# A change to a kernel

A Trainium2 kernel in Tile for eight cores. Each change is traced through the code before it is run; then its result is given, and at the end why.

## The inputs

From the reference program:

~~~python
D_MODEL = 1024
BATCH = 1
SEQ = 512
DEPTH = 2
N_META = 16
EPS = 1e-6
A_HEADS = 4
A_WIDTH = D_MODEL
A_HEAD_DIM = A_WIDTH // A_HEADS
A_CHUNK = 64
B_WIDTH = D_MODEL
B_BLOCKS = 8
B_BLOCK_DIM = B_WIDTH // B_BLOCKS
B_CONV = 4
LRU_C = 8.0
C_HEADS = D_MODEL // 128
C_QK_DIM = D_MODEL // (2 * C_HEADS)
C_V_DIM = 2 * C_QK_DIM
ROT_DIM = C_QK_DIM // 4
ROPE_THETA = 500000.0
Q_BLOCK = 128
D_FF = 4 * D_MODEL
N_AB = (DEPTH + 1) // 2
N_C = DEPTH // 2
AB_SPLITS = [A_WIDTH, A_WIDTH, A_WIDTH, A_WIDTH, A_HEADS, A_HEADS, B_WIDTH, B_WIDTH]
AB_IN = sum(AB_SPLITS)
C_SPLITS = [C_HEADS * 2 * C_QK_DIM, C_HEADS * 2 * C_QK_DIM, C_HEADS * C_V_DIM]
C_IN = sum(C_SPLITS)
kernel_name = "hybrid_mlstm_rglru_diffattn_trunk"
~~~

The reference program's inputs, by name, type and shape, before any split over the cores:

~~~text
x: bfloat16 [1, 512, 1024]
meta_tokens: bfloat16 [16, 1024]
norm_mix: bfloat16 [2, 1024]
norm_mlp: bfloat16 [2, 1024]
norm_final: bfloat16 [1024]
ab_w_in: bfloat16 [1, 1024, 6152]
ab_if_bias: bfloat16 [1, 8]
mlstm_norm: bfloat16 [1, 1024]
lru_conv_w: bfloat16 [1, 4, 1024]
lru_conv_b: bfloat16 [1, 1024]
lru_w_r: bfloat16 [1, 8, 128, 128]
lru_b_r: bfloat16 [1, 1024]
lru_w_i: bfloat16 [1, 8, 128, 128]
lru_b_i: bfloat16 [1, 1024]
lru_lambda: bfloat16 [1, 1024]
ab_w_out: bfloat16 [1, 2048, 1024]
c_w_in: bfloat16 [1, 1024, 3072]
c_lambda: bfloat16 [1, 4, 64]
c_subln: bfloat16 [1, 128]
c_w_out: bfloat16 [1, 1024, 1024]
mlp_w1: bfloat16 [2, 1024, 4096]
mlp_w2: bfloat16 [2, 4096, 1024]
~~~

## The kernel

This version passes the check below. Parts that the changes do not touch are left out, as marked.

~~~python
import contextlib
import math
import ml_dtypes
import numpy as np
import concourse.bass as bass
from concourse import mybir
G8 = [list(range(8))]
BF = mybir.dt.bfloat16
F32 = mybir.dt.float32
ACT = mybir.ActivationFunctionType
ALU = mybir.AluOpType
AX = mybir.AxisListType
T = 528
NM = 16
HT = 264
QW = 272
HS = (256, 272)
HW = 136
CS = (256, 128, 144)
CO = (0, 256, 384)
SEQ = 512
D = 1024
KT = 8
EPS = 1e-6
LAM_INIT = 0.8 - 0.6 * math.exp(-0.3 * 1)
NEG = -1e30
# ... lines 27 to 79 left out
def kernel(tc, ins, outs):
# ... lines 81 to 83 left out
    V, S, PE, GP, SP = nc.vector, nc.scalar, nc.tensor, nc.gpsimd, nc.sync
# ... lines 85 to 87 left out
    with contextlib.ExitStack() as stk:
# ... lines 89 to 93 left out
        def W(shape, name, dt=BF):
            return wp.tile(shape, dt, name=name)
        def A(shape, name, dt=F32, tag=None):
            return ap.tile(shape, dt, name=name, tag=tag or name)
        def Hh(n, name, tag=None):
            return [hp_.tile([128, m], F32, name=f"{name}{p}", tag=f"{tag or name}{p}") for p, m in enumerate(n)]
# ... lines 100 to 102 left out
        def load_cols(name, off, n, src=win):
            t = W([128, KT, n], name)
            SP.dma_start(out=t[:], in_=src[0, :, bass.ds(off, n)].rearrange("(k p) c -> p k c", p=128))
            return t
        xr = [A([128, D], f"xr{i}", BF) for i in range(5)]
        SP.dma_start(out=xr[0][0:NM, :], in_=ins["meta_tokens"][:, :])
# ... lines 109 to 116 left out
        S.dma_start(out=grow[:], in_=ins["norm_mix"][0, :].rearrange("(k p) -> k p", p=128))
        ifb = W([128, 8], "ifb")
        GP.dma_start(out=ifb[:], in_=ins["ab_if_bias"][0:1, :].partition_broadcast(128).squeeze(1))
        GP.dma_start(out=prow[0:4, :], in_=ins["lru_conv_w"][0, :, :])
        for r_, src in ((4, ins["lru_conv_b"][0:1, :]), (5, ins["lru_b_r"][0:1, :]), (6, ins["lru_b_i"][0:1, :]),
                        (7, ins["lru_lambda"][0:1, :])):
            GP.dma_start(out=prow[r_:r_ + 1, :], in_=src)
        GP.dma_start(out=prow[8:10, :], in_=ins["mlstm_norm"][0, :].rearrange("(k p) -> k p", p=128))
        GP.dma_start(out=prow[10:12, :], in_=ins["norm_mlp"][:, :])
        GP.dma_start(out=prow[12:13, :], in_=ins["norm_mix"][1:2, bass.ds(pid * 128, 128)])
        GP.dma_start(out=prow[13:14, :], in_=ins["c_subln"][0:1, :])
        gfb = W([128, 128], "gfb")
        GP.dma_start(out=gfb[:], in_=ins["norm_final"][:].unsqueeze(0).partition_broadcast(128).squeeze(1))
        lvb = W([128, 256], "lvb")
        GP.dma_start(out=lvb[:], in_=ins["c_lambda"][0:1].rearrange("o a b -> o (a b)").partition_broadcast(128).squeeze(1))
        wg = load_cols("wg", 4096, 8)
        wxb = load_cols("wxb", 4104 + pid * 128, 128)
# ... lines 134 to 190 left out
        epsc = W([128, 1], "epsc", F32)
        V.memset(epsc[:], EPS)
        def mm(ps, pairs):
            n = len(pairs)
            for i, (l, r) in enumerate(pairs):
                PE.matmul(ps, lhsT=l, rhs=r, start=(i == 0), stop=(i == n - 1))
        def rpow(o, i, e=-0.5):
            S.activation(o, i, ACT.Ln, bias=epsc[0:o.shape[0], :])
            S.activation(o, o, ACT.Exp, scale=e)
        def rsq(o, i):
            S.activation(o, i, ACT.Abs_reciprocal_sqrt, bias=epsc[0:o.shape[0], :])
        mps = contextlib.ExitStack()
        psum = mps.enter_context(tc.psum_pool(name="ps0", bufs=4))
        def P2():
            return psum.tile([128, 2, 512], F32, name="ps")
        def both(w_):
            ps = P2()
            for p in range(2):
                mm(ps[:, p, 0:HT], [(w_(k), hnT[:, k, HT * p:HT * p + HT]) for k in range(KT)])
            return ps
        def own(w_):
            ps = P2()
            for c in range(2):
                mm(ps[:, c, 0:QW], [(w_[:, k, 128 * c:128 * c + 128], hnq[:, k, :]) for k in range(KT)])
            return ps
        def h2v(t):
            return t.rearrange("p (a b) -> p a b", a=2)
        c0 = math.sqrt(2.0 / math.pi)
        KN = [128, 128, 128, 128, 16]
        ET = mybir.EngineType
# ... lines 221 to 225 left out
        def warm0(n):
            for _ in range(n):
                PE.matmul(wps[:, 0, :], lhsT=ones[:], rhs=wsrc[:], start=True, stop=True)
        gT = A([128, KT, 1], "gT", BF)
        hnT = A([128, KT, T], "hnT", BF)
# ... lines 231 to 234 left out
        pp = psum.tile([128, 2, 1024], BF, name="ps")
# ... lines 236 to 240 left out
        def rows(i):
            n = KN[i]
            junk = rp.tile([128, D], BF, name="junk")
            sts[i] = rp.tile([128, 2], F32, name="st", bufs=5)
            if i == 2:
                V.scalar_tensor_tensor(out=junk[0:n, :], in0=xr[i][0:n, :], scalar=1.0 / D, in1=xr[i][0:n, :], op0=ALU.mult, op1=ALU.mult,
                                       accum_out=sts[i][0:n, 0:1])
            else:
                S.activation(junk[0:n, :], xr[i][0:n, :], ACT.Square, scale=1.0 / 32, accum_out=sts[i][0:n, 0:1])
            rpow(sts[i][0:n, 1:2], sts[i][0:n, 0:1])
        def turn_rows(i):
            n = KN[i]
            hr = rp.tile([128, D], BF, name="hr")
            V.tensor_scalar_mul(hr[0:n, :], xr[i][0:n, :], sts[i][0:n, 1:2])
            tps[i] = psum.tile([128, KT, 256], BF, name="ps")
            for k in range(KT):
                PE.transpose(tps[i][:, k, 0:n], hr[0:n, 128 * k:128 * k + 128], ident[0:n, 0:n])
        def put_rows(i):
            n = KN[i]
            m = 4 if i == 3 else KT
            V.tensor_mul(hnT[:, 0:m, 128 * i:128 * i + n], tps[i][:, 0:m, 0:n], gT[:, 0:m].to_broadcast([128, m, n]))
            for k in range(m, KT):
                S.activation(hnT[:, k, 128 * i:128 * i + n], tps[i][:, k, 0:n], ACT.Copy, scale=gTf[:, k:k + 1])
        wgr = W([128, KT, 2, 64], "wgr")
        ibf = W([128, 1], "ibf", F32)
        for g in range(2):
            GP.tensor_copy(wgr[:, :, g, :], wg[:, :, bass.ds(head + 4 * g, 1)].to_broadcast([128, KT, 64]))
        rows(0)
        rows(1)
# ... lines 270 to 282 left out
        def gates(p):
            mm(gps[:, p, 0:HT], [(wgr[:, k, :, :].rearrange("p a b -> p (a b)"), hnT[:, k, HT * p:HT * p + HT]) for k in range(KT)])
# ... lines 285 to 290 left out
        pp = psum.tile([128, 2, 1024], BF, name="ps")
        PE.transpose(pp[:, 0, 0:14], prow[:, :], ident[0:14, 0:14])
        for g in range(2):
            GP.tensor_copy(ibf[64 * g:64 * g + 64, :], ifb[64 * g:64 * g + 64, bass.ds(head + 4 * g, 1)])
        lp = W([128, 2, 64], "lp", F32)
        lv4 = lvb[:].rearrange("p (a b) -> p a b", a=4)
        GP.tensor_mul(lp[:], lv4[:, 0:4:2, :], lv4[:, 1:4:2, :])
        V.tensor_copy(hnq[:], hnT[:, :, bass.ds(par * 256, QW)])
        V.tensor_copy(pf[:], pp[:, 0, 0:14])
        xps = both(lambda k: wxb[:, k, :])
        F = A([128, T], "F")
        Gt = A([128, T], "Gt")
        M = A([128, T], "M")
        zmin = A([128, T], "zmin")
        lnv = A([128, T], "lnv")
        lo, hi = slice(0, 64), slice(64, 128)
        S.activation(h2v(lnv[hi, :]), gps[hi, :, 0:HT], ACT.Abs, bias=ibf[hi, :])
        S.activation(lnv[hi, :], lnv[hi, :], ACT.Exp, scale=-1.0)
        S.activation(lnv[hi, :], lnv[hi, :], ACT.Ln, bias=1.0)
        S.copy(h2v(xbp[:, 3:3 + T]), xps[:, :, 0:HT])
        V.tensor_scalar(out=h2v(zmin[hi, :]), in0=gps[hi, :, 0:HT], scalar1=ibf[hi, :], scalar2=0.0, op0=ALU.add, op1=ALU.min)
        diag = W([128, 4, 128], "diag")
        for jj in range(4):
            V.tensor_scalar_mul(diag[:, jj, :], ident[:], pf[:, CW + jj:CW + jj + 1])
        V.tensor_tensor_scan(F[hi, :], zmin[hi, :], lnv[hi, :], 0.0, ALU.add, ALU.subtract)
        for r_ in (lo, hi):
            V.scalar_tensor_tensor(out=h2v(Gt[r_, :]), in0=gps[lo, :, 0:HT], scalar=ibf[lo, :], in1=h2v(F[hi, :]), op0=ALU.add, op1=ALU.subtract)
        nbg = W([128, 2], "nbg", F32)
        V.tensor_scalar_mul(nbg[:], pf[:, BR:BI + 1], 0.5)
        sp_t = W([128, 4], "sp_t", F32)
        S.activation(sp_t[:, 0:1], pf[:, LM:LM + 1], ACT.Abs)
        S.activation(sp_t[:, 1:2], sp_t[:, 0:1], ACT.Exp, scale=-1.0)
        S.activation(sp_t[:, 2:3], sp_t[:, 1:2], ACT.Ln, bias=1.0)
        sub_s = W([128, 1], "sub_s", F32)
        ls = W([128, 2], "ls", F32)
        le = W([128, 2], "le", F32)
        for j in range(2):
            S.activation(lp[:, j, :], lp[:, j, :], ACT.Copy, accum_out=ls[:, j:j + 1])
        S.activation(le[:], ls[:], ACT.Exp)
        V.tensor_scalar(out=sp_t[:, 3:4], in0=pf[:, LM:LM + 1], scalar1=-1.0, scalar2=0.0, op0=ALU.mult, op1=ALU.max)
        sp4 = W([128, 2], "sp4", F32)
# ... lines 332 to 351 left out
        ops = own(wo)
        S.activation(tho[:], ops[:, :, 0:QW], ACT.Tanh, scale=0.5)
        V.tensor_scalar(out=gg[:], in0=gg[:], scalar1=0.044715 * c0, scalar2=c0, op0=ALU.mult, op1=ALU.add)
        V.tensor_mul(gg[:], gg[:], gx[:])
        V.tensor_scalar_add(h2v(xc[:]), cps[:, :, 0:HT], pf[:, CB:CB + 1])
# ... lines 357 to 361 left out
        for ps, w_ in ((rps, wr), (ips, wi)):
            for p in range(2):
                PE.matmul(ps[:, p, 0:HT], lhsT=w_[:], rhs=xcb[:, HT * p:HT * p + HT], start=True, stop=True)
        Ti = A([128, T], "Ti")
        Tr = A([128, T], "Tr")
# ... lines 367 to 371 left out
        vv = A([128, 5, 256], "vv", BF)
        S.activation(h2v(Tr[:]), rps[:, :, 0:HT], ACT.Tanh, scale=0.5, bias=nbg[:, 0:1])
        S.activation(h2v(Ti[:]), ips[:, :, 0:HT], ACT.Tanh, scale=0.5, bias=nbg[:, 1:2])
        S.activation(ga[:], Tr[:], ACT.Exp, scale=sp4[:, 1:2], bias=sp4[:, 1:2])
        S.activation(T2[:], Tr[:], ACT.Tanh, scale=sp4[:, 0:1], bias=sp4[:, 0:1])
        S.activation(a2[:], ga[:], ACT.Square)
        S.activation(gg[:], gg[:], ACT.Tanh)
# ... lines 379 to 383 left out
        def decay(i):
            n = KN[i]
            V.scalar_tensor_tensor(out=ar[0:n, i, :], in0=nmq[0:n, :], scalar=gcol[0:n, i:i + 1], in1=cap[0:n, i, :], op0=ALU.add, op1=ALU.min)
        for i in range(5):
            n = KN[i]
            jk = rp.tile([128, 128], F32, name="jk")
            V.scalar_tensor_tensor(out=jk[0:n, 0:n], in0=Gt[0:n, 128 * i:128 * i + n], scalar=1.0, in1=ident[0:n, 0:n],
                                   op0=ALU.mult, op1=ALU.mult, accum_out=gcol[0:n, i:i + 1])
        decay(0)
        V.scalar_tensor_tensor(out=xc[:], in0=Ti[:], scalar=1.0, in1=xc[:], op0=ALU.add, op1=ALU.mult)
        decay(1)
        V.scalar_tensor_tensor(out=a2[:], in0=a2[:], scalar=1.0, in1=T2[:], op0=ALU.add, op1=ALU.mult)
        V.scalar_tensor_tensor(out=gg[:], in0=gg[:], scalar=1.0, in1=gx[:], op0=ALU.add, op1=ALU.mult)
        S.copy(h2v(kT[:, 0, :]), kps[0][:, :, 0:HT])
        S.activation(a2[:], a2[:], ACT.Ln, scale=1.0 / 16)
        S.activation(a2[:], a2[:], ACT.Exp, scale=0.5)
        for i in range(2, 5):
            decay(i)
# ... lines 402 to 404 left out
        hs = A([128, T], "hs")
        V.tensor_tensor_scan(hs[:], ga[:], a2[:], 0.0, ALU.mult, ALU.add)
        yb = A([128, T], "yb", BF)
        V.tensor_mul(yb[:], hs[:], gg[:])
# ... lines 409 to 412 left out
        first = contextlib.ExitStack()
        cc = first.enter_context(tc.collective(replica_groups=G8, shared_outs=[t[:] for t in ya_all + [yb_all] + n1b[0] + n1b[1]], sems=8))
        if True:
            inc = cc.remote_dma_broadcast_einops(yb_all[:], yb[:], remote_sem=cc.sems[2], repeat="R p f -> S p R f")
            cc.wait_inc(cc.sems[2], inc, acquire=[yb_all[:]])
            Dm = A([128, 5, QW], "Dm", BF)
            qps = own(wq)
            S.copy(h2v(kT[:, 1, :]), kps[1][:, :, 0:HT])
            S.copy(qT[:], qps[:, :, 0:QW])
            S.activation(Dm[:, 0:4, :], ar[:, 0:4, :], ACT.Exp)
            S.activation(Dm[0:16, 4, :], ar[0:16, 4, :], ACT.Exp)
            S.activation(em[:], em[:], ACT.Exp)
            sd = A([128, 5, QW], "sd", BF)
            sps = []
            def inner(j):
                ps = P2()
                m = 2 if j < 2 else 1
                for i in range(2 * j, 2 * j + m):
                    n = KN[i]
                    mm(ps[0:n, i - 2 * j, 0:QW], [(kT[:, c, 128 * i:128 * i + n], qT[:, c, :]) for c in range(2)])
                n = KN[2 * j]
                sl = slice(2 * j, 2 * j + m)
                V.scalar_tensor_tensor(out=sd[0:n, sl, :], in0=ps[0:n, 0:m, 0:QW], scalar=1.0 / 16,
                                       in1=Dm[0:n, sl, :], op0=ALU.mult, op1=ALU.mult)
            def vals(i0, i1):
                ps = P2()
                n = KN[i0]
                ps_v = ps[:].rearrange("p a (b v) -> p (a b) v", b=2)
                for i in range(i0, i1):
                    mm(ps_v[0:n, i - i0, :], [(hnT[:, k, 128 * i:128 * i + n], wv[:, k, :]) for k in range(KT)])
                S.copy(vv[0:n, i0:i1, :], ps_v[0:n, 0:i1 - i0, :])
# ... lines 444 to 454 left out
            vlt = psum.tile([128, 2 * D], BF, name="ps")
# ... lines 456 to 466 left out
            def half(h):
                return slice(HW * h, HW * h + HW)
            def denominator(h):
                sl = half(h)
                den[h] = P2()
                mm(den[h][:, 0, 0:HW], [(ones[0:KN[i], :], sd[0:KN[i], i, sl]) for i in range(5)])
                S.activation(rin[:, sl], den[h][:, 0, 0:HW], ACT.Abs)
                V.tensor_max(rin[:, sl], rin[:, sl], em[:, sl])
                S.activation(rin2[:, sl], rin[:, sl], ACT.Square, scale=math.sqrt(EPS))
            def numerator(h, c):
                sl = half(h)
                num[h, c] = P2()
                mm(num[h, c][:, 0, 0:HW], [(vv[0:KN[i], i, 128 * c:128 * c + 128], sd[0:KN[i], i, sl]) for i in range(5)])
            def gated(h, c):
                sl = half(h)
                V.scalar_tensor_tensor(out=hh[:, c, sl], in0=tho[:, c, sl], scalar=1.0, in1=num[h, c][:, 0, 0:HW], op0=ALU.add, op1=ALU.mult)
                S.activation(sqa[:, c, sl], hh[:, c, sl], ACT.Square, scale=1.0 / 32)
            def finish(h, ps):
                sl = half(h)
                mm(ps, [(ident[:], rin2[:, sl])] + [(ones[:], sqa[:, c, sl]) for c in range(2)])
                S.activation(ra[:, sl], ps, ACT.Abs_reciprocal_sqrt)
            def give(h):
                sl = half(h)
                for c in range(2):
                    V.scalar_tensor_tensor(out=ya[h][:, half(c)], in0=hh[:, c, sl], scalar=mnh[:, c:c + 1], in1=ra[:, sl], op0=ALU.mult, op1=ALU.mult)
                inc = cc.remote_dma_broadcast_einops(ya_all[h][:], ya[h][:], remote_sem=cc.sems[h], repeat="R p f -> S p R f")
                cc.wait_inc(cc.sems[h], inc, acquire=[ya_all[h][:]])
            denominator(0)
            for c in range(2):
# ... lines 496 to 507 left out
        def bank(dt=F32):
            return psum.tile([128, 512 if dt == F32 else 1024], dt, name="ps")
        def warm(n):
            for _ in range(n):
                PE.matmul(wbank[:, 0:512], lhsT=ident[:], rhs=w1[0][:, 0, :], start=True, stop=True)
        parts0 = {(0, 0): (0, HW), (0, 1): (HW, 256), (1, 0): (256, 256 + HW), (1, 1): (256 + HW, T)}
        ops = {k: bank() for k in parts0}
        wbank = psum.tile([128, 512], F32, name="wb", bufs=1)
        def own_part(key):
            lo_, hi_ = parts0[key]
            first = True
            for i in range(5):
                a, b, n = max(lo_, 128 * i), min(hi_, 128 * i + KN[i]), KN[i]
                if a < b:
                    PE.matmul(ops[key][:, a - lo_:b - lo_], lhsT=xs[0:n, i, :], rhs=ident[0:n, a - 128 * i:b - 128 * i], start=first, stop=False)
                    first = False
            for c in range(8):
                PE.matmul(ops[key][:, 0:hi_ - lo_], lhsT=wout[:, 8 + c, :], rhs=yb_all[:, c, lo_:hi_], start=False, stop=False)
        own_part((0, 0))
        own_part((0, 1))
        if True:
            finish(1, bank()[:, 0:HW])
            give(1)
        own_part((1, 0))
        own_part((1, 1))
        mix.close()
        ap = stk.enter_context(tc.sbuf_pool(name="a1", bufs=1, reuse_waits="tile"))
        rp = stk.enter_context(tc.sbuf_pool(name="r1", bufs=2, reuse_waits="tile"))
        L1 = (256, 256)
        def pair(lead, name, ns, dt=BF):
            return [A(lead + [n], f"{name}{p}", dt) for p, n in enumerate(ns)]
        def gathered(name, ns):
            return pair([128, 8], name + "_all", ns), pair([8], name + "_ss", ns)
        def bcast(dst, src, pat, **kw):
            sem = sems.pop()
            dst, src = (t if isinstance(t, bass.AP) else t[:] for t in (dst, src))
            inc = cc.remote_dma_broadcast_einops(dst, src, remote_sem=sem, **{kw.get("how", "repeat"): pat})
            cc.wait_inc(sem, inc, acquire=[dst])
        class Norm:
            def __init__(self, name, ns, bufs):
                self.ns, self.all, self.ss, self.sq = ns, bufs[0], bufs[1], {}
                self.hg, self.row = pair([128], name + "_hg", ns), pair([1], name + "_row", ns)
            def scale(self, p, h, gcol, sl=slice(None)):
                V.tensor_scalar_mul(self.hg[p][:, sl], h, gcol)
            def post(self, p, sl=slice(None)):
                bcast(self.all[p][:, :, sl], self.hg[p][:, sl], "R p f -> S p R f")
            def send(self, p, h, gcol, step=512):
                for a in range(0, self.ns[p], step):
                    sl = slice(a, min(a + step, self.ns[p]))
                    self.scale(p, h[:, sl], gcol, sl)
                    self.post(p, sl)
            def squares(self, p, h, sl=None):
                if sl is None or sl.start == 0:
                    self.sq[p] = rp.tile([128, QW], BF, name="sq")
                S.activation(self.sq[p][:, sl or slice(0, self.ns[p])], h, ACT.Square)
            def send_ss(self, p, vec=True):
                n = self.ns[p]
                ps = bank()
                PE.matmul(ps[0:1, 0:n], lhsT=ones[:, 0:1], rhs=self.sq[p][:, 0:n], start=True, stop=True)
                V.tensor_copy(self.row[p][:], ps[0:1, 0:n]) if vec else S.copy(self.row[p][:], ps[0:1, 0:n])
                bcast(self.ss[p], self.row[p], "R p f -> S (R p) f")
            def rstd(self, p, out_):
                n = self.ns[p]
                ps = bank()
                PE.matmul(ps[:, 0:n], lhsT=ones8[:], rhs=self.ss[p][:], start=True, stop=True)
                rsq(out_, ps[:, 0:n])
        class Mlp:
            def __init__(self, l, ns, order, chunks, recv):
                self.l, self.ns, self.recv, self.chunks = l, ns, recv, chunks
                self.x, self.y = order
                self.pss = {}
                self.act = pair([128, 4], "act_", ns)
                self.part = pair([128, 8], "part_", [c[2] for c in chunks])
                self.rb = pair([128], "rb_", ns, F32)
            def evacuate(self, p, f, ps):
                n = self.ns[p]
                rl = rp.tile([128, QW], BF, name="rl")
                V.scalar_tensor_tensor(out=rl[:, 0:n], in0=ps[:, 0:n], scalar=0.0, in1=self.rb[p][:], op0=ALU.max, op1=ALU.mult)
                S.activation(self.act[p][:, f, :], rl[:, 0:n], ACT.Square)
            def part_up(self, nrm, fs, a, b):
                for f in fs:
                    if a == 0:
                        self.pss[f] = bank()
                    mm(self.pss[f][:, a:b], [(w1[self.l][:, k, 128 * f:128 * f + 128], nrm.all[self.x][:, k, a:b]) for k in range(KT)])
            def up(self, p, f, nrm):
                n = self.ns[p]
                ps = bank()
                mm(ps[:, 0:n], [(w1[self.l][:, k, 128 * f:128 * f + 128], nrm.all[p][:, k, :]) for k in range(KT)])
                if f == 0:
                    nrm.rstd(p, self.rb[p][:])
                self.evacuate(p, f, ps)
            def down(self, j, dts):
# ... lines 600 to 606 left out
                for ps, dt_ in zip(pss, dts):
                    if dt_ % 2:
                        V.tensor_copy(self.part[j][:, dt_, :], ps[:, 0:n])
                    else:
                        S.copy(self.part[j][:, dt_, :], ps[:, 0:n])
            def exchange(self, j):
                bcast(self.recv[j], self.part[j], "R p S f -> S p R f", how="rearrange")
            def run(self, nrm, fold):
                x_, y_ = self.x, self.y
# ... lines 616 to 619 left out
                if self.l:
                    nrm.send_ss(y_)
                nrm.rstd(x_, self.rb[x_][:])
                self.part_up(nrm, (2, 3), cut_, end)
# ... lines 624 to 627 left out
                if self.l:
                    exchanges(recv1 + fin_all + [fms_all], 7)
                self.up(y_, 0, nrm)
                for dt_ in range(8):
# ... lines 632 to 648 left out
        h1 = Hh(HS, "h1")
        recv0 = pair([128, 8], "recv0_", CS)
        m0 = Mlp(0, HS, (0, 1), ((0, 0, 256), (1, 0, 128), (1, 128, 144)), recv0)
        gn = pf[:, NM0:NM0 + 1]
        def head_part(key):
            (p, h), n = key, parts0[key][1] - parts0[key][0]
            for j in range(8):
                hd, c = j // 2, j % 2
                PE.matmul(ops[key][:, 0:n], lhsT=wout[:, j, :], rhs=ya_all[h][:, 2 * hd + p, HW * c:HW * c + n], start=False, stop=(j == 7))
        def leave(key, post):
            (p, h), n = key, parts0[key][1] - parts0[key][0]
            sl, ps = slice(HW * h, HW * h + n), ops[key][:, 0:n]
            n1.scale(p, ps, gn, sl)
            if post:
                n1.post(p, slice(None) if p else sl)
            n1.squares(p, ps, sl)
            S.copy(h1[p][:, sl], ps)
        sems = list(cc.sems[3:])
        if True:
            head_part((0, 0))
            leave((0, 0), True)
            head_part((1, 0))
            head_part((0, 1))
            leave((0, 1), True)
            head_part((1, 1))
            leave((1, 0), False)
            leave((1, 1), True)
            m0.part_up(n1, (0, 1), 0, HW)
            for p in range(2):
                n1.send_ss(p)
            m0.part_up(n1, (2, 3), 0, HW)
        qf = A([128, 640], "qf", BF)
        kf = A([128, T], "kf", BF)
        vc = A([128, 5, 129], "vc", BF)
        V.memset(vc[:, :, 128:129], 1.0)
        qz = A([128, 2, 4, 16], "qz", BF)
        kz = A([128, 2, 16], "kz", BF)
        V.memset(qz[:], 0.0)
        V.memset(kz[:], 0.0)
        et = [A([16, 2, 128], f"et{i}", BF) for i in range(4)]
        for i in range(4):
            V.memset(et[i][:], 0.0)
        q0z = A([128, 2, 128], "q0z", BF)
        V.memset(q0z[:], 0.0)
        first.close()
        FS = (256, 128, 128)
        n2 = Norm("n2", CS, gathered("n2", CS))
        yc_all = pair([128, 8], "yc_all", L1)
        n3 = Norm("n3", L1, gathered("n3", L1))
        recv1 = pair([128, 8], "recv1_", FS)
        fms_all = A([128, 8, 1], "fms_all", F32)
        fin_all = [A([128, 8, 65 * n // 128], f"fin_all{j}", F32) for j, n in enumerate(FS)]
        section = stk.enter_context(contextlib.ExitStack())
        def exchanges(tiles, n):
            nonlocal cc, sems
            section.close()
            cc = section.enter_context(tc.collective(replica_groups=G8, shared_outs=[t[:] for t in tiles], sems=n))
            sems = list(cc.sems)
        exchanges(recv0 + n2.all + n2.ss, 9)
        g2 = pf[:, NX1:NX1 + 1]
        h2 = Hh(CS, "h2")
        def total0(j):
            n = CS[j]
            p, o, _ = m0.chunks[j]
            ps = bank()
            mm(ps[:, 0:n], [(ident[:], recv0[j][:, r, :]) for r in range(8)])
            V.tensor_add(h2[j][:], ps[:, 0:n], h1[p][:, o:o + n])
            n2.send(j, h2[j][:], g2)
            n2.squares(j, h2[j][:])
        def fold0():
            total0(0)
            yield
            n2.send_ss(0)
            yield
            yield
        m0.run(n1, fold0())
        rb2 = pair([128], "rbc", CS, F32)
        h2s = [pair([128], f"h2{k}", CS) for k in "hl"]
        rcol = A([128, 5], "rcol")
        def proj(w_, p):
            ps = bank()
            mm(ps[:, 0:CS[p]], [(w_[:, k, :], n2.all[p][:, k, :]) for k in range(KT)])
            return ps
        def rope(ps, p, sc):
            n = CS[p]
            sl = slice(CO[p], CO[p] + n)
            ca = rp.tile([128, QW], BF, name="ca")
            cb = rp.tile([128, QW], BF, name="cb")
            V.scalar_tensor_tensor(out=ca[:, 0:n], in0=ps[:, 0:n], scalar=sc, in1=cosb[:, sl], op0=ALU.mult, op1=ALU.mult)
            V.scalar_tensor_tensor(out=cb[:, 0:n], in0=ps[:, 0:n], scalar=sc, in1=sinb[:, sl], op0=ALU.mult, op1=ALU.mult)
            return ca, cb
        def turn(cs, p):
            n = CS[p]
            ps = bank()
            mm(ps[:, 0:n], [(ident[:], cs[0][:, 0:n]), (rot[:], cs[1][:, 0:n])])
            return ps
        def scaled(ps, p, dst):
            n = CS[p]
            V.tensor_mul(dst[:, CO[p]:CO[p] + n], ps[:, 0:n], rb2[p][:])
        def rcols(blocks, ps):
            for p, b, col in blocks:
                o, n = 128 * b - CO[p], KN[b]
                PE.matmul(ps[0:n, col:col + 1], lhsT=n2.ss[p][:, o:o + n], rhs=ones8[:, 0:1], start=True, stop=True)
            c0_, c1_ = blocks[0][2], blocks[-1][2] + 1
            rsq(rcol[:, c0_:c1_], ps[:, c0_:c1_])
        def values(p, b, ps=None):
            o, n = 128 * b - CO[p], KN[b]
            ps = bank() if ps is None else ps
            mm(ps[0:n, 0:128], [(n2.all[p][:, k, o:o + n], wcv[:, k, :]) for k in range(KT)])
            return b, n, ps
        def values_out(v_, vec=False):
            b, n, ps = v_
            if vec:
                V.tensor_scalar_mul(vc[0:n, b, 0:128], ps[0:n, 0:128], rcol[0:n, b:b + 1])
            else:
                S.activation(vc[0:n, b, 0:128], ps[0:n, 0:128], ACT.Copy, scale=rcol[0:n, b:b + 1])
        total0(1)
        q0 = proj(wcq, 0)
        cq = rope(q0, 0, 0.125)
        n2.send_ss(1)
        total0(2)
        k0 = proj(wck, 0)
        ck = rope(k0, 0, 1.0)
        n2.send_ss(2)
        n2.rstd(0, rb2[0][:])
        q0, k0 = turn(cq, 0), turn(ck, 0)
        q1, k1 = proj(wcq, 1), proj(wck, 1)
        scaled(q0, 0, qf)
        scaled(k0, 0, kf)
        cq, ck = rope(q1, 1, 0.125), rope(k1, 1, 1.0)
        n2.rstd(1, rb2[1][:])
        q2, k2 = proj(wcq, 2), proj(wck, 2)
        q1, k1 = turn(cq, 1), turn(ck, 1)
        cq, ck = rope(q2, 2, 0.125), rope(k2, 2, 1.0)
        v0 = values(0, 0, wbank[:, 0:128])
        n2.rstd(2, rb2[2][:])
        q2, k2 = turn(cq, 2), turn(ck, 2)
        scaled(q2, 2, qf)
        scaled(k2, 2, kf)
        scaled(q1, 1, qf)
        scaled(k1, 1, kf)
        v1 = values(0, 1, wbank[:, 128:256])
        rcols([(0, 0, 0), (0, 1, 1), (1, 2, 2), (2, 3, 3), (2, 3, 4), (2, 4, 4)], wbank[:, 256:264])
        values_out(v0)
        values_out(v1)
        S.preload_act_table_set("natural_log_exp_and_others")
        for c in range(2):
# ... lines 796 to 799 left out
        yc = pair([128], "yc", L1)
        exchanges(yc_all + n3.all + n3.ss, 8)
        with tc.psum_pool(name="psa", bufs=1, reuse_waits="tile") as psa:
            sa, st, whole, po, dg, e, o, so, eb = {}, {}, {}, {}, {}, {}, {}, {}, {}
            def two(ap_):
                return ap_.rearrange("p (c k) -> p c k", c=2)
            def scores(i):
                q_ = 16 + 128 * i
                nk = min(128 * i + 144, 512)
                if i == 0:
                    sa[0] = psa.tile([128, 512], F32, name="sa0", tag="pd")[:, 0:288].rearrange("p (c k) -> p c k", c=2)
                    for c in range(2):
                        PE.matmul(sa[0][:, c, :], lhsT=q0z[:, c, :], rhs=kf[:, 0:144], start=(c == 0), stop=False)
                    PE.matmul(sa[0], lhsT=ident[:], rhs=caus[:, 0:144].unsqueeze(1).to_broadcast([128, 2, 144]), start=False, stop=True)
                    return
                ps = sa[i] = psa.tile([128, 2, 512], F32, name="sa", bufs=2)
                for c in range(2):
                    cs = slice(64 * c, 64 * c + 64)
                    PE.matmul(ps[:, c, 0:nk], lhsT=qf[cs, q_:q_ + 128], rhs=kf[cs, 0:nk], start=True, stop=False)
                for c in range(2):
                    PE.matmul(ps[:, c, 128 * i:nk], lhsT=ident[:], rhs=caus[:, 0:nk - 128 * i], start=False, stop=True)
                if i == 3:
                    po[3] = psa.tile([128, 512], F32, name="po")
                    ex = two(po[3][:, 260:292])
                    PE.matmul(ex, lhsT=qf[:, q_:q_ + 128], rhs=kz[:], start=True, stop=False)
                    PE.matmul(ex, lhsT=ident[:], rhs=caus[:, 128:144].unsqueeze(1).to_broadcast([128, 2, 16]), start=False, stop=True)
            def maxima(i):
                nk = min(128 * i + 144, 512)
                nm = rp.tile([128, 2], F32, name="nm")
                V.tensor_reduce(out=nm[:], in_=sa[i][:, :, 0:nk], axis=AX.X, op=ALU.max, negate=True)
                if i == 3:
                    nx = rp.tile([128, 2], F32, name="nx")
                    V.tensor_reduce(out=nx[:], in_=two(po[3][:, 260:292]), axis=AX.X, op=ALU.max, negate=True)
                    V.tensor_tensor(out=nm[:], in0=nm[:], in1=nx[:], op=ALU.min)
                dg[i] = rp.tile([128, 2, 128], BF, name="dg")
                for c in range(2):
                    V.tensor_scalar_mul(dg[i][:, c, :], ident[:], nm[:, c:c + 1])
            def turned(i):
                q_ = 16 + 128 * i
                whole[i] = psa.tile([128, 2, 512], F32, name=f"st{i}", tag=("sa", "st", "sa", "st")[i], bufs=1 if i % 2 else 2)
                sT = st[i] = whole[i][:, :, 0:128 * (i + 1)]
                for b in range(i + 1):
                    for c in range(2):
                        cs = slice(64 * c, 64 * c + 64)
                        PE.matmul(sT[:, c, 128 * b:128 * b + 128], lhsT=kf[cs, 128 * b:128 * b + 128], rhs=qf[cs, q_:q_ + 128],
                                  start=(b == 0), stop=False)
                for c in range(2):
                    PE.matmul(sT[:, c, 128 * i:128 * i + 128], lhsT=ident[:], rhs=caus[:, 144:272], start=False, stop=False)
            def tri_of(i):
                return two(po[3][0:16, 300:332] if i == 3 else whole[i][0:16, 0, 480:512])
            def weights(i):
                w_ = 128 * (i + 1)
                sT = st[i]
                tr = tri_of(i)
                PE.matmul(tr, lhsT=kf[:, w_:w_ + 16], rhs=qz[:, :, i, :], start=(i == 3), stop=False)
                PE.matmul(tr, lhsT=ident[0:16, 0:16], rhs=tri[:].unsqueeze(1).to_broadcast([16, 2, 16]), start=False, stop=False)
                PE.matmul(tr, lhsT=ones[:, 0:16], rhs=dg[i][:, :, 112:128], start=False, stop=(i == 3))
                for c in range(2):
                    PE.matmul(sT[:, c, 0:w_].rearrange("p (b q) -> p b q", q=128), lhsT=ones[:],
                              rhs=dg[i][:, c, :].unsqueeze(1).to_broadcast([128, i + 1, 128]), start=False, stop=True)
                e[i] = rp.tile([128, 2, 512], BF, name="e", bufs=2)
                for c in range(2):
                    S.activation(e[i][:, c, 0:w_], sT[:, c, 0:w_], ACT.Exp)
                S.activation(et[i][:, :, 112:128], tr, ACT.Exp)
            def mix_values(i):
                if i == 2:
                    po[2] = psa.tile([128, 512], F32, name="po2", tag="pd")
                elif i == 0:
                    po[0] = psa.tile([128, 512], F32, name="po0", tag="st")
                for c in range(2):
                    mm(po[i][:, 129 * c:129 * c + 129], [(e[i][:, c, 128 * b:128 * b + 128], vc[:, b, :]) for b in range(i + 1)]
                       + [(et[i][:, c, :], vc[0:16, i + 1, :])])
            def weighed(i):
                l0_, l1_ = po[i][:, 128:129], po[i][:, 257:258]
                t1 = rp.tile([128, 128], F32, name="t1")
                V.tensor_scalar(out=t1[:], in0=po[i][:, 129:257], scalar1=l0_, scalar2=nlam[:], op0=ALU.mult, op1=ALU.mult)
                ll = rp.tile([128, 2], F32, name="ll")
                V.tensor_scalar(out=ll[:, 0:1], in0=l0_, scalar1=l1_, scalar2=math.sqrt(EPS), op0=ALU.mult, op1=ALU.mult)
                o[i] = rp.tile([128, 128], F32, name="o")
                V.scalar_tensor_tensor(out=o[i][:], in0=po[i][:, 0:128], scalar=l1_, in1=t1[:], op0=ALU.mult, op1=ALU.add)
                V.tensor_mul(ll[:, 1:2], ll[:, 0:1], ll[:, 0:1])
                eb[i] = ll[:, 1:2]
            def power(i):
                jo = rp.tile([128, 128], BF, name="jo")
                so[i] = rp.tile([128, 1], F32, name="so")
                S.activation(jo[:], o[i][:], ACT.Square, scale=1.0 / math.sqrt(128.0), accum_out=so[i][:])
            def rnorm(i):
                S.activation(so[i][:], so[i][:], ACT.Ln, bias=eb[i])
                S.activation(so[i][:], so[i][:], ACT.Exp, scale=-0.5)
            def subnorm(i):
                yq = rp.tile([128, 128], BF, name="yq")
                V.tensor_scalar_mul(yq[:], o[i][:], so[i][:])
                PE.transpose(po[i][:, 340:404].bitcast(BF), yq[:], ident[:])
            def put(i, vec=False):
                if vec:
                    V.tensor_scalar_mul(yc[i // 2][:, 128 * (i % 2):128 * (i % 2) + 128], po[i][:, 340:404].bitcast(BF), sub_s[:])
                    return
                S.activation(yc[i // 2][:, 128 * (i % 2):128 * (i % 2) + 128], po[i][:, 340:404].bitcast(BF), ACT.Copy, scale=sub_s[:])
            def warm1(n, w_=512):
                for _ in range(n):
                    PE.matmul(wst[:, 0, 0:w_], lhsT=ones[:], rhs=w1[0][:, 0, 0:w_], start=True, stop=True)
            scores(3)
            scores(2)
            pv = psa.tile([128, 512], F32, name="pv", tag="pd")
            v2 = values(1, 2, pv[:, 256:384])
            v3, v4 = values(2, 3, pv[:, 0:128]), values(2, 4, pv[:, 128:256])
            maxima(3)
            turned(3)
            maxima(2)
            for c in range(2):
                cs = slice(64 * c, 64 * c + 64)
                S.copy(q0z[cs, c, :], qf[cs, 16:144])
            for j in range(3):
                GP.tensor_copy(h2s[0][j][:], h2[j][:])
                GP.tensor_sub(h2s[1][j][:], h2[j][:], h2s[0][j][:])
            values_out(v2)
            values_out(v3)
            values_out(v4)
            weights(3)
            scores(1)
            turned(2)
            maxima(1)
            weights(2)
            scores(0)
            maxima(0)
            mix_values(3)
            turned(1)
            weighed(3)
            power(3)
            rnorm(3)
            weights(1)
            mix_values(2)
            turned(0)
            weighed(2)
            power(2)
            rnorm(2)
            weights(0)
            po[1] = psa.tile([128, 512], F32, name="po1", tag="sa", bufs=2)
            for n in (512, 256):
                PE.matmul(po[1][:, 0:n], lhsT=ones[:], rhs=w1[0][:, 0, 0:n], start=True, stop=True)
            subnorm(3)
            mix_values(1)
            subnorm(2)
            put(3)
            put(2)
            bcast(yc_all[1], yc[1], "R p f -> S p R f")
            weighed(1)
            power(1)
            mix_values(0)
            rnorm(1)
            weighed(0)
            power(0)
            wst = psa.tile([128, 2, 512], F32, name="wst", tag="sa", bufs=2)
            warm1(4)
            subnorm(1)
            rnorm(0)
            warm1(1, 384)
            put(1, True)
            bcast(yc_all[0][:, :, 128:256], yc[0][:, 128:256], "R p f -> S p R f")
            subnorm(0)
            put(0)
            S.preload_act_table_set("abs_reciprocal_sqrt_and_small")
            bcast(yc_all[0][:, :, 0:128], yc[0][:, 0:128], "R p f -> S p R f")
        psum = psx.enter_context(tc.psum_pool(name="ps2", bufs=7, reuse_waits="tile"))
        wbank = psum.tile([128, 512], F32, name="wb", bufs=1)
        h3s = [pair([128], f"h3{k}", L1) for k in "hl"]
        gm = pf[:, NM1:NM1 + 1]
        yps = {p: bank() for p in (1, 0)}
        parts = {1: ((0, 112, 1, 16), (112, 256, 2, 0)), 0: ((0, 240, 0, 16), (240, 256, 1, 0))}
        for p in (1, 0):
            for a, b, c, o in parts[p]:
                for k in range(2):
                    PE.matmul(yps[p][:, a:b], lhsT=ident[:], rhs=h2s[k][c][:, o:o + b - a], start=(a == 0 and k == 0), stop=False)
            ps = yps[p][:, 0:256]
            for c in range(8):
                PE.matmul(ps, lhsT=wco[:, c, :], rhs=yc_all[p][:, c, :], start=False, stop=(c == 7))
            if p == 0:
                n3.send_ss(1, False)
            n3.send(p, ps, gm, 128 if p else 512)
            n3.squares(p, ps)
        for p in (1, 0):
# ... lines 981 to 986 left out
        def residual(j):
            p, o, n = m1.chunks[j]
            ps = fps[j] = bank()
            for t in range(n // 128):
                for k in range(2):
                    PE.matmul(ps[:, 128 * t:128 * t + 128], lhsT=h3s[k][p][:, o + 128 * t:o + 128 * t + 128], rhs=ident[:], start=(t == 0 and k == 0), stop=False)
        def total1(j):
            n = FS[j]
            m = n // 128
            ps = fps[j]
            for t in range(m):
                for r in range(8):
                    PE.matmul(ps[:, 128 * t:128 * t + 128], lhsT=recv1[j][:, r, 128 * t:128 * t + 128], rhs=ident[:], start=False, stop=(t == m - 1 and r == 7))
            V.tensor_tensor(out=fin[j][:, 0:64 * m].bitcast(BF).rearrange("p (t d) -> p t d", t=m), in0=ps[:, 0:n].rearrange("p (t d) -> p t d", t=m),
                            in1=gfb[:].unsqueeze(1).to_broadcast([128, m, 128]), op=ALU.mult)
            if j == 2:
                bcast(fin_all[2][:, :, 0:64], fin[2][:, 0:64], "R p f -> S p R f")
            for t in range(m):
                jo = rp.tile([128, 128], BF, name="jo")
                S.activation(jo[:], ps[:, 128 * t:128 * t + 128], ACT.Square, scale=1.0 / 32,
                             accum_out=fms[:] if j == 2 else fin[j][:, 64 * m + t:64 * m + t + 1])
            if j == 2:
                bcast(fms_all, fms, "R p f -> S p R f")
            else:
                bcast(fin_all[j], fin[j], "R p f -> S p R f")
        rfs = {}
        def rows_rstd(j):
            m = FS[j] // 128
            ms = rp.tile([128, 2], F32, name="ms")
            V.tensor_reduce(out=ms[:, 0:m], in_=(fms_all[:] if j == 2 else fin_all[j][:, :, 64 * m:65 * m]).rearrange("p r m -> p m r"), axis=AX.X, op=ALU.add)
            rfs[j] = rf = rp.tile([128, 2], F32, name="rf")
            rsq(rf[:, 0:m], ms[:, 0:m])
        def store(j, part=None):
            p, o, n = m1.chunks[j]
            rf = rfs[j]
            for t in range(n // 128) if part is None else (part,):
                i = 2 * p + o // 128 + t
                ot = wp.tile([128, 8, 128], BF, name=f"ot{i}", tag=("wq", "wk", "wv", "wo")[i])
                for a, b in (((0, 4), (4, 8)) if j == 2 else ((0, 8),)):
                    V.tensor_scalar_mul(ot[:, a:b, :], fin_all[j][:, a:b, 64 * t:64 * t + 64].bitcast(BF), rf[:, t:t + 1])
                    eng = S if a else SP
                    eng.dma_start(out=out[0, 128 * i:128 * i + 128, 128 * a:128 * b], in_=ot[:, a:b, :].rearrange("p r d -> p (r d)"))
        def fold1():
            residual(0)
            total1(0)
            yield
            residual(1)
            yield
            rows_rstd(0)
            yield
        m1.run(n3, fold1())
        store(0, 0)
        residual(2)
        total1(1)
        warm(4)
        total1(2)
        store(0, 1)
        rows_rstd(1)
        store(1)
# ... lines 1046 to 1049 left out
~~~

## The check

Each version is built for the chip and then run in the instruction-level simulator with its race detector on. The run must end, and the outputs must be finite and agree with the reference within bounds. A version can fail by a data race, a semaphore race, a deadlock, NaN or inf, wrong values, a read of memory that it has not written, or a refusal by the build. The simulator fills memory that was never written with NaN and refuses most reads of bytes that still belong to an earlier tile. Tile gives a tile its slot at its first write; tiles of one tag take their slots in the order in which the code first writes them, while other ready work may be reordered; a deadlock over slots is found when the kernel is built. The race detector takes semaphore waits and drains, with what follows from them, as order. Queue order serves between TensorE's matmuls and transposes, except in the row-tile case below; on another engine it does not order a compute instruction's write after an earlier compute instruction's read, whatever the distance. It also counts as data races, when nothing orders them, two engines on one PSUM bank and 32-partition quadrant, reads included; two matmuls from different row tiles of one tiling mode into one bank and quadrant; and two Pool instructions in which different Q7 cores both read or both write the same 16 partitions, the cores being counted from each operand's start partition. A wait on an engine's compute instruction covers its earlier compute instructions. Most reads of SBUF or PSUM bytes last written under another tensor's name are refused, padding included.

## Change 1, to the kernel above

~~~diff
--- before.py
+++ after.py
@@ -884,8 +884,7 @@
                 so[i] = rp.tile([128, 1], F32, name="so")
                 S.activation(jo[:], o[i][:], ACT.Square, scale=1.0 / math.sqrt(128.0), accum_out=so[i][:])
             def rnorm(i):
-                S.activation(so[i][:], so[i][:], ACT.Ln, bias=eb[i])
-                S.activation(so[i][:], so[i][:], ACT.Exp, scale=-0.5)
+                GP.tensor_scalar(out=so[i][:], in0=so[i][:], scalar1=eb[i], scalar2=-0.5, op0=ALU.add, op1=ALU.pow)
             def subnorm(i):
                 yq = rp.tile([128, 128], BF, name="yq")
                 V.tensor_scalar_mul(yq[:], o[i][:], so[i][:])
@@ -926,19 +925,19 @@
             turned(1)
             weighed(3)
             power(3)
-            rnorm(3)
             weights(1)
             mix_values(2)
             turned(0)
             weighed(2)
             power(2)
-            rnorm(2)
+            rnorm(3)
             weights(0)
             po[1] = psa.tile([128, 512], F32, name="po1", tag="sa", bufs=2)
             for n in (512, 256):
                 PE.matmul(po[1][:, 0:n], lhsT=ones[:], rhs=w1[0][:, 0, 0:n], start=True, stop=True)
             subnorm(3)
             mix_values(1)
+            rnorm(2)
             subnorm(2)
             put(3)
             put(2)
@@ -1015,7 +1014,7 @@
             ms = rp.tile([128, 2], F32, name="ms")
             V.tensor_reduce(out=ms[:, 0:m], in_=(fms_all[:] if j == 2 else fin_all[j][:, :, 64 * m:65 * m]).rearrange("p r m -> p m r"), axis=AX.X, op=ALU.add)
             rfs[j] = rf = rp.tile([128, 2], F32, name="rf")
-            rsq(rf[:, 0:m], ms[:, 0:m])
+            GP.tensor_scalar(out=rf[:, 0:m], in0=ms[:, 0:m], scalar1=EPS, scalar2=-0.5, op0=ALU.add, op1=ALU.pow)
         def store(j, part=None):
             p, o, n = m1.chunks[j]
             rf = rfs[j]
~~~

### Trace

1. Hunks in order.
   - Hunk 1: `rnorm(i)` loses two ScalarE activations (Ln with bias `eb[i]`, Exp with scale -0.5). It gains one `GP.tensor_scalar` on `so[i]`, in place, [128,1] F32, scalar1 the pointer `eb[i]` = `ll[:, 1:2]`, scalar2 -0.5, ops add then pow.
   - Hunk 2: `rnorm(3)` moves from after `power(3)` to after `power(2)`; `rnorm(2)` moves to after `mix_values(1)`. Tags involved: `so`, `ll`, `o`, in pool `rp` with bufs=2.
   - Hunk 3: `rows_rstd` replaces `rsq(rf, ms)` by `GP.tensor_scalar` with EPS and -0.5, add then pow, on [128,m] of `rf` and `ms`.

2. Arithmetic of hunk 1. Old: Ln(so + eb), then Exp(-0.5 x), which is (so+eb)^-0.5. New: (so + eb) pow -0.5. `so` is a mean of squares; `eb` is `ll[:,0]` squared, with `ll[:,0]` = l0·l1·sqrt(EPS). The base is positive provided l0 and l1 are not zero; they are sums of exponentials with the row maximum subtracted, about 1 or more, so eb is at least near 1e-6. No negative base, no NaN.

3. Arithmetic of hunk 3. `rsq` uses `Abs_reciprocal_sqrt` with bias `epsc`, memset to EPS. New: (ms + EPS)^-0.5, with `ms` a sum of squares. Same value; F32 in and out.

4. Legality on GpSimd. `so[i]`, `eb[i]`, `rf`, `ms` all come from `rp.tile`; the second `rp` is `tc.sbuf_pool(name="r1", bufs=2 ...)`, hence SBUF. The rule that GpSimd cannot access PSUM is not touched. The pointer scalar is [128,1] F32, full partitions, and the immediate is fp32. Is pow legal on this engine? The Trainium skill does not say either way; it lists elementwise work as possible on GpSimd but slow. No printed line refuses it. This stays a residual uncertainty.

5. Slots of `so`, bufs=2, first writes in code order: so3 (`power(3)`), so2, so1, so0.
   - so3 and so2 fill the two slots. so1 in `power(1)` needs so3 released; its last reader is `subnorm(3)`, `V.tensor_scalar_mul(yq[:], o[i][:], so[i][:])`, which stands before `power(1)`.
   - so0 needs so2 released; `subnorm(2)` stands before `power(0)`. In the new order `rnorm(2)` precedes `subnorm(2)`.
   - No cycle: `subnorm(3)` needs `rnorm(3)`, which needs `power(3)` and `weighed(3)`, all earlier.

6. Slots of `ll`: ll3, ll2 at `weighed(3)`, `weighed(2)`; ll1 at `weighed(1)` needs ll3's last reader. That is now `rnorm(3)` on Pool, placed after `power(2)` and before `weighed(1)`. ll0 at `weighed(0)` needs `rnorm(2)`, placed before `subnorm(2)`, earlier. For `rnorm(1)`: before `weighed(0)`; `rnorm(0)`: after `warm1(4)`. Neither gates a further `ll`. Closed.

7. Could the move make `rnorm(3)` be read before written? `subnorm(3)` follows `rnorm(3)` in the text; `subnorm(2)` directly follows `rnorm(2)`. `o` tags: o1 in `weighed(1)` needs `subnorm(3)`, earlier. `yq` order 3,2,1,0 is unchanged. RAW holds in trace order, and Tile derives the semaphore waits from the recorded accesses.

8. Pool neighbours. Earlier GP work here is `GP.tensor_copy(h2s[0][j][:], h2[j][:])` and `GP.tensor_sub`. The Trainium skill warns that consecutive Pool instructions do not order the Q7 cores across different partitions. Each `rnorm` starts at the same partition 0 on all operands, so core k touches only 16k..16k+15. Between rnorms, buffers differ or return through `subnorm` and `power`. The in-place `so[i]` is elementwise on one core. `ms` and `rf` are likewise 128-partition aligned. Cores reading each other's partitions do not occur.

9. Cross-engine accesses: `so` written by ScalarE `accum_out`, then read and written by Pool, then read by VectorE; `ll` written by VectorE and read by Pool; `rf` written by Pool and read by VectorE in `store`. Tracked tiles all, so Tile supplies each wait. The accumulator write belongs to the activation that `power` issues.

10. Activation tables. `power` uses Square, `put` Copy, `weights` Exp; `S.preload_act_table_set("natural_log_exp_and_others")` stays before. Removing Ln does not invalidate that set for Exp. After the block, `abs_reciprocal_sqrt_and_small` is preloaded; `n3.rstd` still uses `rsq`. Removing `rsq` from `rows_rstd` only removes a user.

11. `rf` columns: j=0 has m=2, both read via `rf[:, t:t+1]`; j=1, 2 have m=1, t=0 only. `ms[:, 0:m]` is fully written by `V.tensor_reduce` before the Pool read. `rfs`/`rf` bufs=2: rf0 and rf1 are printed; rf2 needs `store(0, 1)` done, which precedes `rows_rstd(1)`. Pool's read of `ms` releases its slot. The lines after `store(1)` are left out.

12. PSUM: moved `rnorm` touches none; PE, S and V accesses to `po` banks keep their order. GP waits between `weights(0)` and `subnorm(3)` only delay VectorE, and no Pool instruction waits on anything later.

13. Weighing. No fault found. The riskiest new access is Pool reading `eb[i]` while `ll` rotates, closed by `rnorm(3)` standing ahead of `weighed(1)` and by Tile's release dependence. The open point is whether the build takes add-then-pow on Pool. Forecast: the version passes, with a refusal by the build as the second possibility.

Verdict before the run: it passes the check (chance of passing: 85 in 100).

### Result

The version was refused by the build.

~~~text
AssertionError: tensor_scalar on nc.gpsimd: op0=add and op1=pow must each be one of bypass, add, subtract, mult, max, min, is_equal, is_gt, is_ge, is_le, is_lt, the Pool engine's TENSOR_SCALAR op set (neuron-cc: NCC_IXCG966 "Instruction engine check failed (Pool)"; a bit-vector op pair is a Vector-engine-only form there, NCC_IBIR766). not_equal and the bit-vector ops run on nc.vector.tensor_scalar; divide, pow, mod and abs_max on neither engine's tensor_scalar
~~~

## Why change 1 failed

Another version passed the same check. Against the failing version (the hunks that bear on the fault; 5 others are left out):

~~~diff
--- before.py
+++ after.py
@@ -884,7 +891,8 @@
                 so[i] = rp.tile([128, 1], F32, name="so")
                 S.activation(jo[:], o[i][:], ACT.Square, scale=1.0 / math.sqrt(128.0), accum_out=so[i][:])
             def rnorm(i):
-                GP.tensor_scalar(out=so[i][:], in0=so[i][:], scalar1=eb[i], scalar2=-0.5, op0=ALU.add, op1=ALU.pow)
+                S.activation(so[i][:], so[i][:], ACT.Ln, bias=eb[i])
+                S.activation(so[i][:], so[i][:], ACT.Exp, scale=-0.5)
             def subnorm(i):
                 yq = rp.tile([128, 128], BF, name="yq")
                 V.tensor_scalar_mul(yq[:], o[i][:], so[i][:])
@@ -1014,7 +1022,7 @@
             ms = rp.tile([128, 2], F32, name="ms")
             V.tensor_reduce(out=ms[:, 0:m], in_=(fms_all[:] if j == 2 else fin_all[j][:, :, 64 * m:65 * m]).rearrange("p r m -> p m r"), axis=AX.X, op=ALU.add)
             rfs[j] = rf = rp.tile([128, 2], F32, name="rf")
-            GP.tensor_scalar(out=rf[:, 0:m], in0=ms[:, 0:m], scalar1=EPS, scalar2=-0.5, op0=ALU.add, op1=ALU.pow)
+            rsq(rf[:, 0:m], ms[:, 0:m])
         def store(j, part=None):
             p, o, n = m1.chunks[j]
             rf = rfs[j]
~~~

The build stops at a `tensor_scalar` on `nc.gpsimd` whose pair is `op0=add` and `op1=pow`. Two lines of the change have that pair: `GP.tensor_scalar(out=so[i][:], in0=so[i][:], scalar1=eb[i], scalar2=-0.5, op0=ALU.add, op1=ALU.pow)` in `rnorm`, and the one in `rows_rstd` with `scalar1=EPS`. The message does not say which it met; likely `rnorm(3)`, since it is called before `rows_rstd(0)` can be reached through `m1.run(n3, fold1())`.

The deciding rule comes from the message: in `tensor_scalar` on Pool each op must be one of bypass, add, subtract, mult, max, min and five comparisons. `add` is in that set, `pow` is not. The message adds that `pow` is on neither engine's `tensor_scalar`, so naming VectorE instead would be refused too. Slots, values and the moved calls play no part.

The repair restores the two ScalarE activations in `rnorm`, Ln with `bias=eb[i]` then Exp with `scale=-0.5`, and `rsq(rf[:, 0:m], ms[:, 0:m])` in `rows_rstd`. Both instructions with that pair are gone, so this cures the fault and does not hide it. Whether the passing version also moved `rnorm(3)` and `rnorm(2)` is not printed; the message does not turn on their places.

On a chip. The build refuses this version, so no program exists and nothing reaches a chip.

The trace in hindsight. Step 4 went wrong. It asked "Is pow legal on this engine?" and answered "No printed line refuses it", then carried the point forward as a residual uncertainty, step 13 left it open, and the verdict still gave 85 in 100 for a pass. It had checked memory and operand shape only, not the op. That the skill pages give no `tensor_scalar` op set for Pool is true, but that silence was taken as leave.

The code gave a hint: every printed inverse square root goes through ScalarE, `rpow` with Ln and Exp, `rsq` with `Abs_reciprocal_sqrt`, and `ALU.pow` appears nowhere in the printed passing code. The printed Pool compute is only `tensor_copy`, `tensor_mul` and `tensor_sub`. This suggests the doubt but does not prove the rule.

Step 12 also misplaces the Pool work: `rnorm(3)` stands before `weights(0)`, and no Pool line stands between `weights(0)` and `subnorm(3)`. This has no bearing on the refusal. The arithmetic of steps 2 and 3 stands as algebra; not run.

To carry over. When a change moves an elementwise step to Pool's `tensor_scalar`, check each ALU op against the set that engine accepts; a legal memory and operand shape do not make `pow` legal, and the message allows it on neither engine's `tensor_scalar`.
